# A change to a kernel

A Trainium2 kernel in raw Bass. Each change is traced through the code before it is run; then its result is given, and at the end why.

## The inputs

From the reference program:

~~~python
D_MODEL = 1024
BATCH = 1
SEQ = 512
DEPTH = 1
MEM_LEN = 256
HEAD_DIM = 64
ATTN_WIDTH = D_MODEL // 2
N_Q_HEADS = ATTN_WIDTH // HEAD_DIM
N_KV_HEADS = N_Q_HEADS // 4
Q_PER_KV = N_Q_HEADS // N_KV_HEADS
WINDOW = 128
BLOCK = 128
CONV_CH = D_MODEL // 4
CONV_WIDTH = 31
MEM_WIDTH = D_MODEL // 4
N_MEM_HEADS = MEM_WIDTH // HEAD_DIM
MIX_WIDTH = ATTN_WIDTH + CONV_CH + MEM_WIDTH
ROPE_THETA = 500000.0
ROPE_DIM = HEAD_DIM // 4
D_FF = 256 * math.ceil(8 * D_MODEL / 3 / 256)
EPS = 1e-6
Q_COLS = N_Q_HEADS * HEAD_DIM
KV_COLS = N_KV_HEADS * HEAD_DIM
GLU_COLS = 2 * CONV_CH
MQ_COLS = N_MEM_HEADS * HEAD_DIM
IN_COLS = Q_COLS + 2 * KV_COLS + GLU_COLS + MQ_COLS
SPLITS = [Q_COLS, Q_COLS + KV_COLS, Q_COLS + 2 * KV_COLS, Q_COLS + 2 * KV_COLS + GLU_COLS]
DEPTH_2 = 2
N_MIXERS = 2
N_HEADS = 16
N_KV_HEADS_2 = 4
GROUP = N_HEADS // N_KV_HEADS_2
IDX_HEADS = 8
IDX_DIM = 64
TOPK_MAX = 256
Q_BLOCK = 128
ROPE_THETA_2 = 10000.0
CONV_WIDTH_2 = 3
NORM_EPS = 1e-6
def setup_inputs(seed=0):
    out = dict(first_inputs(seed))
    for name, value in second_inputs(seed + 1).items():
        if name != "x":
            out[name + "_2"] = value
    return out
def setup_inputs(seed=0):
    import zlib
    import numpy as np
    out = dict(_drawn_inputs(seed))
    spreads = {}
    factors = {'g_q': 7.972,
     'g_k': 7.877,
     'sinks': 64.0,
     'b_dw': 3.859,
     'g_conv_ln': 2.918,
     'b_conv_ln': 8.0,
     'g_mem': 8.0,
     'g_mq': 8.0,
     'g_mk': 8.0,
     'norm1_g_2': 4.602,
     'norm2_g_2': 7.299,
     'attn_q_norm_g_2': 8.0,
     'attn_k_norm_g_2': 8.0,
     'idx_k_ln_g_2': 8.0,
     'idx_k_ln_b_2': 8.0}
    for name, (base, spread) in spreads.items():
        noise = np.random.default_rng([zlib.crc32(name.encode()), seed]).standard_normal(out[name].shape)
        drawn = base * np.exp(spread * noise) if base else spread * noise
        out[name] = __import__('jax').numpy.asarray(drawn.astype(out[name].dtype))
    for name, factor in factors.items():
        out[name] = (out[name] * factor).astype(out[name].dtype)
    return out
~~~

## The kernel

This version passes the check below. Parts that the changes do not touch are left out, as marked.

~~~python
from contextlib import ExitStack
import math
import numpy as np
import concourse.bass as bass
from concourse import mybir
ALU = mybir.AluOpType
ACT = mybir.ActivationFunctionType
F32 = mybir.dt.float32
F32R = mybir.dt.float32r
BF16 = mybir.dt.bfloat16
I32 = mybir.dt.int32
AX_X = mybir.AxisListType.X
P = 128
T = 512
# ... lines 15 to 19 left out
TT = T // P
# ... lines 21 to 24 left out
LEAD = 3
# ... lines 26 to 29 left out
ADA = 512
# ... lines 31 to 60 left out
class Marks:
    def __init__(self, sem, keys):
        self.sem, self.keys, self.given = sem, list(keys), 0
        self.value = {k: n + 1 for n, k in enumerate(self.keys)}
        assert len(self.value) == len(self.keys)
    def at(self, key):
        assert self.keys[self.given] == key, (key, self.keys[self.given])
        self.given += 1
        return self.sem
def build(nc, A, out):
    ctx = ExitStack()
    with ctx:
        def sem(name):
            return ctx.enter_context(nc.semaphore(name))
# ... lines 75 to 91 left out
        (matsA, _, qnA, ropA, memx, mh_hi, mh_lo, qA, kA, vA, mq, mk, mv, _, glu, conv, sig, pA, pTA, hsA, hrA,
         ident16A, mask16A, qscA, qnsA, osbA) = stage_memory([
            ("matsA", NMATS, F32), ("roomA", 2 * P, F32), ("qnA", 2 * T, F32), ("ropA", 2 * T, F32), ("memx", KC * M, F32), ("mh_hi", KC * M, F32R), ("mh_lo", KC * M, F32R),
            ("qA", 4 * T, F32), ("kA", T, F32), ("vA", TT * 2 * HV, F32), ("mq", 2 * T, F32), ("mk", 2 * M, F32),
# ... lines 96 to 99 left out
        _, outA_lo, outA_hi = stage_memory([("under_outA", 4 * P, F32), ("outA_lo", KC * T, F32R), ("outA_hi", KC * T, F32R)])
        (matsB, _, qB, kB, vB, qi, ki, _, dmask, score, relu, pB, pTB, qnB, hsB, hrB, ropB, kraw,
         ident16B, mask16B, qscB, qnsB, osbB) = \
            stage_memory([
                ("matsB", NMATS, F32), ("roomB", 2 * P, F32), ("qB", 8 * T, F32), ("kB", 2 * T, F32), ("vB", TT * 4 * HV, F32),
                ("qi", 4 * T, F32), ("ki", T, F32), ("roomB2", 2 * T, F32), ("dmask", 9 * P, BF16),
                ("score", 9 * P, F32), ("relu", 2 * T, F32), ("pB", 4 * T, F32),
                ("pTB", 4 * T, F32), ("qnB", 2 * T, F32), ("hsB", 2 * T, F32), ("hrB", T, F32), ("ropB", 2 * T, F32),
                ("kraw", T, F32), ("ident16B", P, BF16), ("mask16B", 2 * P, BF16), ("qscB", 64, F32), ("qnsB", 64, F32),
                ("osbB", 4 * P, F32)])
        _, ada_turned = stage_memory([("under_turned", 42 * T, F32), ("ada_turned", ADA, F32)])
        _, raw2_hi, raw2_lo = stage_memory([("under_raw2", 28 * T, F32), ("raw2_hi", KC * T, F32R), ("raw2_lo", KC * T, F32R)])
        zc, _, c_sb, tap, y_hi, y_lo = stage_memory([
# ... lines 113 to 123 left out
        token_std = keep("token_std", TT)
        token_rstd = keep("token_rstd", TT)
# ... lines 126 to 131 left out
        wi = keep("wi", TT * 8)
        spare = keep("spare", 1)
        ada_four = keep("ada_four", ADA // P)
        ada_room = nc.dram_tensor("ada_room", (P, 4 * TT), F32).ap()
        ada_part, ada_back = wi[:, 0:4 * TT], wi[:, 4 * TT:8 * TT]
        tab_one, tab_two, tab_sin, tab_cos = (ada_raw[:, n * T:(n + 1) * T] for n in range(4))
        def bank(n):
            return ps[:, n * T:(n + 1) * T]
# ... lines 140 to 144 left out
        def f32(ap):
            return ap.bitcast(F32)
# ... lines 147 to 149 left out
        PAIRS_A = [("win", j, b) for j in range(4) for b in range(TT)] + [("mem", j, b) for j in range(2) for b in range(TT)]
        PAIRS_B = [("dsa", j, b) for b in range(TT) for j in range(8)]
        TILES_A = ["g0", "a0", "kA", "g1", "a1", "vA", "qA0", "qA1", "qA2", "qA3", "mq0", "mq1",
                   "mk0", "mk1", "mv0", "mv1"]
        TILES_B = ["ki", "wi", "qi0", "qi1", "qi2", "qi3", "vB0", "vB1", "kB0", "kB1"] + [f"qB{t}" for t in range(8)]
        first_job, at = {}, 0
        for stage, count in (("ffn0", UP_JOBS + DOWN_JOBS), ("mixA", len(TILES_A)), ("outA", KC),
                             ("ffn1", UP_JOBS + DOWN_JOBS), ("mixB", len(TILES_B)), ("outB", KC),
# ... lines 158 to 234 left out
        HEADS = [t for t in TILES_A + TILES_B if has_norm(t) or has_rope(t)]
# ... lines 236 to 238 left out
        def step_of_rope(t):
            if t == "ki":
                return 6
            at = (TILES_A if t in TILES_A else TILES_B).index(t)
# ... lines 243 to 246 left out
        ROPES = [t for tiles in (TILES_A, TILES_B) for m in range(len(tiles) + 4) for t in ropes_at(tiles, m)]
# ... lines 248 to 259 left out
        h_roped = Marks(sem("h_roped"), ROPES)
        def ring_of(t):
            mine = [u for u in RINGED if (u in TILES_A) == (t in TILES_A)]
            return mine, mine.index(t)
# ... lines 264 to 270 left out
        def turned(t):
            if t == "qB7":
# ... lines 273 to 281 left out
        def norm_columns(t, which):
            n = [u for u in NORMS if (u in TILES_A) == (t in TILES_A)].index(t)
            hr, count = (hrA if t in TILES_A else hrB), (2 * MT if t[:2] == "mk" else 2 * TT)
            return hr[:, which * 64 + n * 8:which * 64 + n * 8 + count]
        evac = Marks(sem("evac"), [t for t in TILES_A + TILES_B if is_token_major(t) or t == "ki" or t[0] == "g"])
        TURNED = [t for t in TILES_A + TILES_B if is_token_major(t)]
        v_turned = Marks(sem("v_turned"), TURNED)
        v_done = Marks(sem("v_done"), TURNED)
        def tile_bank(t):
            if t in TILES_B:
                return bank(TILES_B.index(t) % 4)
            m = TILES_A.index(t)
# ... lines 294 to 303 left out
        QUERIES = [t for t in TILES_A if is_query(t)], [t for t in TILES_B if is_query(t)]
        PAIRS = PAIRS_A + PAIRS_B
        HALVES = [pair + (half,) for pair in PAIRS for half in range(2)]
        GROUPS = [("a", n) for n in range(len(PAIRS_A) // 2)] + [("b", n) for n in range(len(PAIRS_B) // 2)]
# ... lines 308 to 311 left out
        def group_of(pair):
            return GROUPS[PAIRS.index(pair) // 2]
        def first_pair(group):
            return PAIRS[2 * GROUPS.index(group)]
        def group_places(low, group):
            kind, j, b = first_pair(group)
            turned = bank(7)[:, 0:2 * P]
            if kind == "dsa":
                return ((h_lo if low else h_hi)[:, j * T:(j + 2) * T].rearrange("p (k t) -> p k t", k=2)
                        [:, :, b * P:(b + 1) * P], turned.rearrange("p (k t) -> p k t", k=2))
            return (oA_lo if low else oA_hi)[j if kind == "win" else 6 + j][:, b * P:(b + 2) * P], turned
        def scores_of(pair, n):
            s = 2 * (PAIRS.index(pair) % 2)
            return ps[:, s * T:(s + 2) * T].rearrange("p (h k) -> p h k", h=2)[:, :, 0:n]
        def small2(what, pair):
            at = 4 * what + 2 * (PAIRS.index(pair) % 2)
            return small[:, at:at + 2]
        def small4(what, group):
            at = 16 + 16 * what + 4 * (GROUPS.index(group) % 4)
            return small[:, at:at + 4]
        u_score = Marks(sem("u_score"), PAIRS)
        u_masked = Marks(sem("u_masked"), [p for p in PAIRS if masked_by_dve(p)])
        u_max = Marks(sem("u_max"), PAIRS)
        u_scaled = Marks(sem("u_scaled"), [p for p in PAIRS if p[0] == "win"])
        u_negmax = Marks(sem("u_negmax"), PAIRS)
        u_exp = Marks(sem("u_exp"), HALVES)
        u_turned = Marks(sem("u_turned"), PAIRS)
        u_pt_act = Marks(sem("u_pt_act"), PAIRS)
        SINKS = [g for g in GROUPS if first_pair(g)[0] == "win"]
        s_shift = Marks(sem("s_shift"), [p for p in PAIRS if p[0] == "win"])
        s_exp = Marks(sem("s_exp"), SINKS)
        s_sum = Marks(sem("s_sum"), SINKS)
        o_out = Marks(sem("o_out"), GROUPS)
# ... lines 345 to 353 stand in the diff
        i_sum = Marks(sem("i_sum"), IDX)
        TOPS = []
        for b in range(1, TT):
            TOPS += [(b, "tri")] + [(b, r, s) for r in range(ROUNDS) for s in ("max", "take")] + [(b, "mask")]
        top = Marks(sem("top"), TOPS)
        ROUND_LIST = [(b, r) for b in range(1, TT) for r in range(ROUNDS)]
        TOPS_AT = {8: (0, 1), 9: (4, 1), 10: (5, 2), 11: (4, 1), 12: (0, 2), 13: (3, 0), 14: (3, 0), 15: (3, 0), 16: (3, 0),
                   17: (1, 0)}
        TOP_EARLY = sum(before + between for before, between in TOPS_AT.values())
        TAPS_AT = {2: 3, 3: 3, 4: 6, 5: 6, 6: 5, 7: 6, 8: 3, 9: 5, 10: 5, 11: 5, 12: 4}
        LATE_TAPS = 2 * CONV_A - sum(TAPS_AT.values())
        LEAVES_BANK = [CONV_A - 1, CONV_A - LATE_TAPS - 1]
        def index_slot(m, part):
            at = 4 * (m - 6) + 2 * part - 2
            return IDX[max(at, 0):at + 2] if 0 <= at < len(IDX) else []
        def index_step(m):
            return index_slot(m, 0) + index_slot(m, 1)
        starts = {1: 0, 2: 2 * P, 3: 5 * P}
        TAB = ["ang", "turns", "whole", "r1p", "r1", "r2p", "r2", "r3p", "r3", "clamp"]
        d_conv = Marks(sem("d_conv"), [(t, c) for c in range(2) for t in range(CONV_A)])
        d_misc = Marks(sem("d_misc"),
# ... lines 375 to 386 left out
        def query_column(pair):
            kind, j, b = pair
            return (j + 4 if kind == "mem" else j) * 2 * TT + b * 2
        def turned_and_kept(pair, pT, width):
            n, at = keys_of(pair), 2 * (PAIRS.index(pair) % 2) * width
# ... lines 392 to 396 left out
        def after(eng, marks, key):
            eng.wait_ge(marks.sem, marks.value[key])
# ... lines 399 to 403 left out
        def _(sp):
# ... lines 405 to 439 left out
            def swap_halves(t):
                if t in TILES_A:
                    sp.wait_ge(swaps_cleared, 1)
                if t in RINGED:
# ... lines 444 to 446 left out
                    if t == "qB7":
# ... lines 448 to 453 left out
                for head in range(0, P, HD):
                    for to, of in ((head, head + half), (head + half, head)):
                        sp.dma_start(turned(t)[to:to + half, :], straight(t)[of:of + half, :]).then_inc(rot_sem(t)[0], 16)
            def mixer(tiles, mix, last, weights):
                J = first_job[mix]
                for j in range(len(tiles) + KC):
                    if j < len(tiles):
                        width = KC * 8 if tiles[j] == "wi" else WT
                        if tiles is TILES_B and j in (4, 5):
# ... lines 463 to 466 left out
                    due = [t for t in tiles if has_rope(t) and j == tiles.index(t) + {"q": 7, "k": 10 if t == "ki" else 9}[t[0]]]
# ... lines 468 to 472 left out
            mixer(TILES_B, "mixB", "outB", "w_mix_b")
# ... lines 474 to 482 left out
        def _(pool):
# ... lines 484 to 506 left out
            def split(first):
# ... lines 508 to 510 left out
                for half in range(2):
                    at = slot * WT + half * WT // 2
                    low = pool.tensor_tensor(w_lo[:, at:at + WT // 2], w_raw[:, at:at + WT // 2],
                                             f32(w_hi[:, at:at + WT // 2]), ALU.subtract)
                low.then_inc(w_lo_done, 1)
            def tables(which, positions, freq, turn):
                pool.wait_ge(ada_sum_done, 8 * ADA_PER_FFN * turn + 4)
                if turn == 2:
                    after(pool, h_roped, "qA3")
# ... lines 520 to 531 left out
                pool.tensor_scalar(tab_two, tab_two, ROUNDER, None, ALU.subtract).then_inc(did("whole"), 1)
                for part, step, before in ((PI_A, "r1", "whole"), (PI_B, "r2", "r1"), (PI_C, "r3", "r2")):
                    stands(before)
                    pool.tensor_scalar(tab_sin, tab_two, part, None, ALU.mult).then_inc(did(step + "p"), 1)
                    stands(step + "p")
                    pool.tensor_tensor(tab_one, tab_one, tab_sin, ALU.subtract).then_inc(did(step), 1)
# ... lines 538 to 541 left out
            for j in range(LEAD):
                split(first_job["mixA"] + j)
            pool.wait_ge(x_done, 16)
            pool.memset(pTA[:, :], 0.0)
            pool.memset(pA[:, T:2 * T], 0.0).then_inc(swaps_cleared, 1)
            pool.dma_start(memx[:, :], A["mem"]).then_inc(stage_in, 16)
            pool.dma_start(matsA[:, :], A["mats"]).then_inc(stage_in, 16)
            def halve_memory(part, done, before):
                after(pool, g_misc, before)
                pool.tensor_tensor(qA[:, 0:part * M], qA[:, 0:part * M], qA[:, part * M:2 * part * M], ALU.add)\
                    .then_inc(g_misc.at(done), 1)
            for j in range(LEAD, len(TILES_A) + KC):
                split(first_job["mixA"] + j)
                if j == 5:
                    pool.wait_ge(stage_in, 32)
                    pool.tensor_tensor(qA[:, :], memx[:, :], memx[:, :], ALU.mult).then_inc(g_misc.at("mem_sq"), 1)
                    halve_memory(4, "mem_sum4", "mem_sq")
                if j == 6:
                    halve_memory(2, "mem_sum2", "mem_sum4")
                    halve_memory(1, "mem_sum", "mem_sum2")
                if j == 11:
                    after(pool, a_misc, "mem_hi")
                    for k in range(4):
                        low = pool.tensor_tensor(chunk(mh_lo, k), chunk(memx, k), f32(chunk(mh_hi, k)), ALU.subtract)
                    low.then_inc(mem_low, 1)
            after(pool, h_roped, "qA3")
            ada_steps(1)
            tables("tabB", "positions_2", col("freq_b"), 2)
            for j in range(LEAD):
                split(first_job["mixB"] + j)
            pool.wait_ge(x_done, 32)
            pool.dma_start(matsB[:, :], A["mats"]).then_inc(stage_in, 16)
            for j in range(LEAD, len(TILES_B) + KC):
                if j == 9:
                    after(pool, h_roped, "qi3")
                if j == 10:
                    after(pool, i_sum, (1, 5))
                if j == 11:
                    after(pool, i_sum, (2, 1))
                if 15 <= j <= 20:
# ... lines 582 to 587 stand in the diff
            def product(ready, dest, pairs, first, last):
                for n, ((s_hi, s_lo), (m_hi, m_lo)) in enumerate(pairs):
                    if ready:
                        ready(n)
                    pe.matmul(dest, s_hi, m_hi, start=first and n == 0, stop=False)
                    pe.matmul(dest, s_hi, m_lo, start=False, stop=False)
                    mm = pe.matmul(dest, s_lo, m_hi, start=False, stop=last and n == len(pairs) - 1)
                return mm
            def weights(first, k, width=P):
                at = (first % RING) * WT + k * width
                return w_hi[:, at:at + width], w_lo[:, at:at + width]
            def take(first, i=0, step=4):
                pe.wait_ge(w_lo_done, i * step + (first + 1 + RING))
            def moving(k, lo=0, width=T):
                return h_hi[:, k * T + lo:k * T + lo + width], h_lo[:, k * T + lo:k * T + lo + width]
            def norm_total(n):
                pe.wait_ge(ss_done, (KC + 1) * (n + 1))
                for b in range(TT):
                    mm = pe.matmul(bank(6)[:, b:b + 1], ssum[:, b * P:(b + 1) * P], ones[:, 0:1], start=True, stop=True)
                mm.then_inc(total_done, 1)
            def idle(count):
                for _ in range(count):
                    pe.matmul(bank(7)[:, 0:P], ones[:, :], ones[:, :], start=True, stop=True)
            def norm_spread(n):
# ... lines 612 to 614 left out
                for b in range(TT):
# ... lines 616 to 618 left out
            def first_two(js, n, pairs=1):
# ... lines 620 to 627 left out
                for pair in range(pairs):
                    last = pair == pairs - 1
# ... lines 630 to 644 left out
            def ffn(n):
                J = first_job[f"ffn{n}"]
                N = 2 * n
                def up(i, first=False, normed_first=None):
# ... lines 649 to 659 left out
                    for s in range(2 * RAW_PAIRS.get(N, 1) if first else 2 if normed_first == 0 else 0, 4):
# ... lines 661 to 663 left out
                        ready = (lambda k: pe.wait_ge(h_lo_done, N * KC + k + 1)) if s == normed_first else None
                        product(ready, bank(s), [(weights(J + s, k), moving(k)) for k in range(KC)], True, True)\
# ... lines 666 to 674 left out
                        c0, c1 = DOWN_CUTS[part], DOWN_CUTS[part + 1]
                        product(None, bank(4 + tile),
                                [(weights(js, c - c0), (chunk(hid_hi, c), chunk(hid_lo, c))) for c in range(c0, c1)],
                                part == 0, part == 3).then_inc(job_done, 1)
                up(0, True, 2)
                if n == 0:
                    up(1, False, 0)
                with pe.Fori(2 if n == 0 else 1, FC // 2) as i:
                    up(i)
                with pe.Fori(0, KC // 2) as i:
                    down(i)
            def project(stage, r, ready_sem, ready, hi, lo):
                J = first_job[stage]
                with pe.Fori(0, KC // 4) as i:
                    for s in range(4):
                        pe.wait_ge(x_done, i * 4 + (8 * r + s - 3))
                        take(J + s, i)
                        chunk_ready = (lambda k: pe.wait_ge(ready_sem, ready - KC + k + 1)) if s == 0 else None
                        product(chunk_ready, bank(s), [(weights(J + s, k), (hi[k], lo[k])) for k in range(KC)],
                                True, True)\
                            .then_inc(job_done, 1)
# ... lines 696 to 701 stand in the diff
                        mm.then_inc(job_done, 1)
            def out_rest(stage, r, hi, lo):
                J = first_job[stage]
                for s in range(2, KC):
                    pe.wait_ge(x_done, 8 * r + s - 3)
                    take(J + s)
                    product(None, bank(s % 4), [(weights(J + s, k), (hi[k], lo[k])) for k in range(KC)], True, True)\
                        .then_inc(job_done, 1)
            def freed(tiles, m):
                if m < 4:
                    return
                t = tiles[m - 4] if tiles is TILES_B else tiles[{4: 1, 5: 0}.get(m, m - 2)]
                if is_token_major(t):
                    after(pe, v_done if tiles is TILES_B else evac, t)
                elif t == "ki" or t[0] == "g":
                    after(pe, evac, t)
                elif t[0] == "a":
                    after(pe, glu_done, t)
                elif is_query(t) or t[:2] == "qi":
                    after(pe, h_scaled, t)
                else:
                    after(pe, h_gained, t)
            def tile_job(tiles, stage, m, n_norm, between):
# ... lines 725 to 727 left out
                ready = (lambda k: pe.wait_ge(h_lo_done, n_norm * KC + k + 1)) if m == 2 else None
# ... lines 729 to 732 left out
                for k in range(KC):
                    if ready:
                        ready(k)
# ... lines 736 to 746 left out
            def turn_tile(tiles, m):
# ... lines 748 to 752 left out
                rows, blocks = (8 if t == "wi" else P), (MT if t[:2] == "mv" else TT)
# ... lines 754 to 757 left out
            def head_sum(t, mats):
# ... lines 759 to 761 left out
                if is_query(t):
# ... lines 763 to 766 left out
                    q = QUERIES[t[1] == "B"].index(t)
                    for b in range(TT):
                        at = q * 2 * TT + b * 2
# ... lines 770 to 777 left out
                for b in range(MT if t[:2] == "mk" else TT):
# ... lines 779 to 782 left out
            def head_spread(t):
# ... lines 784 to 788 left out
                elif h_normed.value[t] > 1:
                    after(pe, h_normed, h_normed.keys[h_normed.value[t] - 2])
                rstd = norm_columns(t, 1)
                for b in range(MT if t[:2] == "mk" else TT):
# ... lines 793 to 797 left out
            def attention(pairs, score, turn, values, sums, std, beside_exp):
                for u in range(len(pairs) + 5):
                    if u == 2:
                        after(pe, a_misc, std)
                        after(pe, u_score, pairs[1])
                        idle(beside_exp)
                    if u < len(pairs):
                        score(pairs[u])
                    if 2 <= u < len(pairs) + 2:
                        turn(pairs[u - 2])
                    if 3 <= u < len(pairs) + 3:
                        values(pairs[u - 3])
                    if u >= 5 and u % 2 == 1:
                        group_turn(group_of(pairs[u - 4]))
                    sums(u)
            def pair_score(pair, q_of, k_of, ident, mask):
                X, n = PAIRS.index(pair), keys_of(pair)
                if X >= 2 and PAIRS[X - 2][0] in ("dsa", "win", "mem"):
                    after(pe, u_exp, PAIRS[X - 2] + (1,))
                to = scores_of(pair, n)
                for half in range(2):
                    rows = slice(half * HD, (half + 1) * HD)
                    mm = pe.matmul(to[:, half, :], q_of(rows), k_of(rows), start=True, stop=mask is None)
                if mask is not None:
                    for half in range(2):
                        mm = pe.matmul(to[:, half, :], ident, mask, start=False, stop=True)
# ... lines 824 to 830 left out
            def pair_turn(pair, p, width, mats):
                X, n = PAIRS.index(pair), keys_of(pair)
                if X >= 1:
                    kept_before(PAIRS[X - 1])
                for half, to in enumerate(turned_places(pair)):
                    after(pe, u_exp, pair + (half,))
                    at = (2 * (X % 2) + half) * width
                    for c in range(n // P):
                        mm = pe.transpose(to[:, c * P:(c + 1) * P], p[:, at + c * P:at + (c + 1) * P], mats[:, 0:P])
                mm.then_inc(u_turned.at(pair), 1)
            def kept_before(pair):
                after(pe, u_pt_act, pair)
            def pair_values(pair, pT, width, values_of):
                X, n = PAIRS.index(pair), keys_of(pair)
                group = group_of(pair)
                G = GROUPS.index(group)
                kept_before(pair)
                if X % 2 == 0 and G >= 1:
                    after(pe, o_norm, GROUPS[G - 1])
                for half in range(2):
                    at = (2 * (X % 2) + half) * width
                    slot = 2 * (X % 2) + half
                    vs = values_of(half)
                    for c, v in enumerate(vs):
                        mm = pe.matmul(bank(6)[:, slot * HV:(slot + 1) * HV], pT[:, at + c * P:at + (c + 1) * P], v,
                                       start=c == 0, stop=c == len(vs) - 1)
                if X % 2 == 1:
                    mm.then_inc(o_out.at(group), 1)
            def group_turn(group):
# ... lines 860 to 866 stand in the diff
                    mm = pe.transpose(bank(7)[:, c * P:(c + 1) * P], osb[:, at:at + P], mats[:, 0:P])
                mm.then_inc(o_turned.at(group), 1)
            pe.wait_ge(job_done, RING)
            idle(30)
            pe.wait_ge(prep, 1)
            ffn(0)
            first_two(first_job["mixA"], 1)
            pe.wait_ge(stage_in, 32)
            def betweenA(m, part):
                if part == 0 and m >= 2 and TILES_A[m - 2] in h_normed.value:
                    head_spread(TILES_A[m - 2])
                if part == 0 and is_token_major(TILES_A[m - 1]):
                    turn_tile(TILES_A, m - 1)
                if part == 0 and has_norm(TILES_A[m - 1]):
                    head_sum(TILES_A[m - 1], matsA)
                if part == 0 and m == 6:
                    after(pe, g_misc, "mem_sum")
                    for q in range(MT):
                        mm = pe.matmul(bank(7)[:, 64 + q:65 + q], qA[:, q * P:(q + 1) * P], ones[:, 0:1],
                                       start=True, stop=True)
                    mm.then_inc(p_misc.at("mem_total"), 1)
# ... lines 888 to 897 left out
            def sumsA(u):
# ... lines 899 to 903 left out
                if LATE_TAPS + 9 <= u < LATE_TAPS + 9 + TT:
# ... lines 905 to 908 left out
                    if b == TT - 1:
                        mm.then_inc(p_misc.at("conv_var"), 1)
                if u == len(PAIRS_A) + 2:
                    out_chunk("outA", 0, oA_hi, oA_lo, ("a", 1), True)
                    after(pe, d_misc, "conv_rstd")
                    for b in range(TT):
# ... lines 915 to 920 left out
            def scoreA(pair):
                kind, j, b = pair
                if PAIRS_A.index(pair) == 1:
                    after(pe, d_conv, (LEAVES_BANK[1], 1))
                if b == 0 and kind == "win":
                    after(pe, h_roped, f"qA{j}")
# ... lines 927 to 955 left out
            def index_pair(pair):
                I = IDX.index(pair[0])
                if I == 0:
                    after(pe, h_roped, "ki")
                if pair[0][0] == 1:
                    after(pe, h_roped, f"qi{pair[0][1] // 2}")
# ... lines 962 to 967 left out
            def betweenB(m, part):
                if part == 0 and m == 5:
                    head_spread("ki")
                if part == 0 and TILES_B[m - 2] in h_normed.value and m > 4:
                    head_spread(TILES_B[m - 2])
# ... lines 973 to 976 left out
                if part == 1 and m == 3:
                    turn_tile(TILES_B, 1)
                if part == 0 and is_token_major(TILES_B[m - 1]) and m > 2:
                    turn_tile(TILES_B, m - 1)
                if part == 0 and has_norm(TILES_B[m - 1]):
                    head_sum(TILES_B[m - 1], matsB)
# ... lines 983 to 986 left out
            for m in range(2, len(TILES_B)):
                tile_job(TILES_B, "mixB", m, 3, betweenB)
            betweenB(len(TILES_B), 0)
            def scoreB(pair):
                _, j, b = pair
                n = (b + 1) * P
                if b == 0:
                    after(pe, h_roped, f"qB{j}")
# ... lines 995 to 1000 left out
            def valuesB(pair):
                _, j, b = pair
                pair_values(pair, pTB, T, lambda half: [vB[:, ((j // 4) * 2 * TT + 2 * q + half) * HV:
                                                           ((j // 4) * 2 * TT + 2 * q + half + 1) * HV]
# ... lines 1005 to 1010 left out
            after(pe, h_scaled, "qB7")
# ... lines 1012 to 1020 left out
            for i in range(2):
                for q in range(0 if i else 2, 12):
                    ready = (lambda k: pe.wait_ge(h_lo_done, 5 * KC + k + 1)) if (i, q) == (0, 2) else None
                    pe.wait_ge(role_done[(q - 4) % 3], i * 4 + ((q - 4) // 3 + 3))
                    take(J + q, i, 12)
                    product(ready, bank(q % 4), [(weights(J + q, k), moving(k)) for k in range(KC)], True, True)\
# ... lines 1027 to 1030 left out
        def _(act):
            def split(first, i, step):
# ... lines 1033 to 1035 left out
                act.activation(chunk(w_hi, slot, WT), chunk(w_raw, slot, WT), ACT.Copy).then_inc(w_hi_done, 1)
            def lead(first, i=0, step=4):
                if first + LEAD < JOBS or step > 4:
                    split(first + LEAD, i, step)
# ... lines 1040 to 1044 left out
            def raw_high(j, gain, n=0):
                act.activation(raw_halves(n)[0][:, bass.ds(j * T, T)], x[:, bass.ds(j * T, T)], ACT.Copy, scale=gain[:, bass.ds(j, 1)])\
                    .then_inc(raw_hi_done, 1)
            def norm(n, shift):
                if n == 0:
                    split(RAW[n] + LEAD, 0, 4)
# ... lines 1051 to 1053 left out
                act.activation(token_std[:, :], bank(6)[:, 0:TT], ACT.Sqrt, bias=tiny[:, 0:1], scale=1.0 / D)\
                    .then_inc(std_done, 1)
                if n:
                    split(RAW[n] + LEAD, 0, 4)
# ... lines 1058 to 1078 left out
            def ffn(n, shift, next_gain=None):
                norm(2 * n, shift)
                J = first_job[f"ffn{n}"]
                def up(i, first=False):
                    for s in range(4):
# ... lines 1084 to 1086 left out
                        elif not (first and s == 0):
# ... lines 1088 to 1092 left out
                        elif first and s % 2 == 0 and u < RAW_PAIRS.get(2 * n, 0):
# ... lines 1094 to 1099 left out
                        elif s % 2 == 0:
# ... lines 1101 to 1103 left out
                        else:
                            act.wait_ge(hid_done, i * 2 + (F + 3))
                            act.activation(hid_hi[:, bass.ds(i * (2 * T) + u * T, T)], chunk(tmp, 2 + u), ACT.Copy)\
                                .then_inc(hid_hi_done, 1)
                def down(i, last):
                    for s in range(8):
                        if not (last and s >= 8 - LEAD):
                            split(J + UP_JOBS + s + LEAD, i, 8)
# ... lines 1112 to 1143 left out
            def head_scale(t, gain, dest):
                if t in RINGED and before_in_ring(t):
                    after(act, h_sin, before_in_ring(t))
                act.activation(dest, tile_bank(t), ACT.Copy, scale=gain).then_inc(h_scaled.at(t), 1)
            def head_gain(t, gain, dest):
# ... lines 1149 to 1151 left out
                act.activation(dest, tile_bank(t)[:, 0:W], ACT.Copy, scale=gain).then_inc(h_gained.at(t), 1)
            def keep_tile(t, m, dest, scale=1.0):
                after(act, v_turned, t)
                of = turn_bank(t)[:, 0:{"mv": M, "wi": TT * 8}.get(t[:2], T)]
                if t != "wi":
                    of = of.rearrange("p (h d) -> p h d", d=HD)
                act.activation(dest, of, ACT.Copy, scale=scale).then_inc(v_done.at(t), 1)
# ... lines 1159 to 1168 left out
                act.activation(std, bank(4)[:, at:at + std.shape[-1]], ACT.Sqrt, bias=tiny[:, 0:1], scale=1.0 / HD)\
                    .then_inc(h_std.at(t), 1)
            def exp_pair(pair, p, width, qsc):
                X, n = PAIRS.index(pair), keys_of(pair)
                after(act, u_negmax, pair)
                after_nth(act, u_turned, X - 2)
                q = query_column(pair)
                for half in range(2):
                    at = (2 * (X % 2) + half) * width
                    act.activation(p[:, at:at + n], scores_of(pair, n)[:, half, :], ACT.Exp,
                                   bias=small2(1, pair)[:, half:half + 1], scale=qsc[:, q + half:q + half + 1])\
                        .then_inc(u_exp.at(pair + (half,)), 1)
            def keep_turned(pair, pT, width):
                X, n = PAIRS.index(pair), keys_of(pair)
                after(act, u_turned, pair)
                after_nth(act, o_out, X // 2 - 1)
                act.activation(*turned_and_kept(pair, pT, width), ACT.Copy).then_inc(u_pt_act.at(pair), 1)
            def sink_exp(group):
                after(act, s_shift, PAIRS[2 * GROUPS.index(group) + 1])
                act.activation(small4(0, group), small4(0, group), ACT.Exp).then_inc(s_exp.at(group), 1)
            def group_high(group):
# ... lines 1190 to 1195 stand in the diff
                        keep_turned(pairs[u - 2], pT, width)
                    if u < len(pairs):
                        exp_pair(pairs[u], p, width, qsc)
                        if u % 2 and pairs[u][0] == "win":
                            sink_exp(group_of(pairs[u]))
                    if u >= 5 and u % 2 == 1:
                        group_high(group_of(pairs[u - 4]))
                    others(u)
            act.wait_ge(consts_in, 16)
            act.activation(c_act[:, :], col("c", 0, KC), ACT.Silu).then_inc(prep, 1)
            act.activation(sink8[:, :], col("sinks", 0, 8), ACT.Copy).then_inc(a_misc.at("sink8"), 1)
            def first_high(w):
                act.wait_ge(w_in[w], 16)
                act.activation(chunk(w_hi, w, WT), chunk(w_raw, w, WT), ACT.Copy).then_inc(w_hi_done, 1)
            first_high(0)
            for j in range(KC):
                act.wait_ge(x_in[j], 16)
                raw_high(j, col("g_ffn1", 0, KC))
                if j in (0, 4):
                    first_high(1 + j // 4)
                square_x(0, j, j % 2)
# ... lines 1217 to 1226 left out
            for m in range(2, len(TILES_A) + 1):
# ... lines 1228 to 1233 left out
                elif t == "kA":
                    head_gain(t, col("g_k"), straight(t))
                elif t[:2] == "mk":
                    head_gain(t, col("g_mk"), chunk(mk, int(t[2]), M))
                elif t in ("vA", "mv0", "mv1"):
# ... lines 1239 to 1242 left out
                    act.activation(features_of(t), tile_bank(t)[:, 0:T if t == "vA" else M], ACT.Copy)\
                        .then_inc(evac.at(t), 1)
                elif t == "g1":
# ... lines 1246 to 1251 left out
                if t == "vA":
                    keep_tile(t, m - 1, values_place(vA, 0, 2 * TT))
# ... lines 1254 to 1259 left out
                if m == 9:
                    after(act, d_misc, ("mem", KC - 1))
                    act.activation(mh_hi[:, :], memx[:, :], ACT.Copy).then_inc(a_misc.at("mem_hi"), 1)
                if m == 13:
                    query_std("A", 8 * len(QUERIES[0]))
            def conv_part(u):
# ... lines 1266 to 1269 left out
                if u == 25:
                    after(act, p_misc, "conv_var")
                    act.activation(hrA[:, 32:32 + TT], bank(5)[:, 0:TT], ACT.Sqrt, bias=tiny[:, 0:1], scale=1.0 / (2 * P))\
# ... lines 1273 to 1278 left out
                if u == 27:
                    for c in range(2):
                        after(act, a_misc, f"conv_y{c}")
                        act.activation(oA_hi[4 + c], chunk(conv, c), ACT.Copy).then_inc(g_hi.at(f"c{c}"), 1)
# ... lines 1283 to 1292 left out
            for m in range(2, len(TILES_B) + 1):
                t = TILES_B[m - 1]
# ... lines 1295 to 1299 left out
                elif t[:2] == "kB":
                    head_gain(t, col("g_k2"), straight(t))
                elif t == "wi":
# ... lines 1303 to 1305 left out
                else:
                    act.activation(features_of(t), tile_bank(t), ACT.Copy).then_inc(evac.at(t), 1)
                if m < len(TILES_B):
# ... lines 1309 to 1314 left out
                if t[:2] == "vB":
                    keep_tile(t, m - 1, values_place(vB, int(t[2]) * 2 * TT, 2 * TT))
# ... lines 1317 to 1320 left out
                for b, h in index_step(m):
                    n = (b + 1) * P
                    I = IDX.index((b, h))
# ... lines 1324 to 1334 left out
            for i in range(2):
                for q in range(12):
# ... lines 1337 to 1342 left out
                    elif role == 0:
                        act.wait_ge(job_done, i * 12 + (J + q + 1 + RING))
                        act.wait_ge(z_done, i * 4 + (l + 1))
                        act.activation(chunk(c_sb, l % 2), bank(q % 4), ACT.Copy).then_inc(c_done, 1)
                    if role == 2:
                        act.wait_ge(y_done, i * 4 + (l + 3))
                        act.activation(y_hi[:, bass.ds(i * (4 * T) + l * T, T)], chunk(tap, l % 2), ACT.Copy).then_inc(y_hi_done, 1)
# ... lines 1350 to 1352 left out
        def _(dve):
            def split(first, i=0, step=4):
                slot = first % RING
                dve.wait_ge(w_hi_done, i * step + (first + 1))
                dve.tensor_tensor(chunk(w_lo, slot, WT), chunk(w_raw, slot, WT), f32(chunk(w_hi, slot, WT)),
                                  ALU.subtract).then_inc(w_lo_done, 1)
            def lead(first, i=0, step=4):
                if first + LEAD < JOBS or step > 4:
                    split(first + LEAD, i, step)
# ... lines 1362 to 1374 left out
            def raw_low(r, j, gain):
                hi, lo = raw_halves(r)
                dve.wait_ge(raw_hi_done, j + (KC * r + 1))
                dve.scalar_tensor_tensor(lo[:, bass.ds(j * T, T)], x[:, bass.ds(j * T, T)], gain[:, bass.ds(j, 1)],
                                         f32(hi[:, bass.ds(j * T, T)]), ALU.mult, ALU.subtract).then_inc(raw_lo_done, 1)
# ... lines 1380 to 1391 left out
            def norm(n, gain, shift):
                if n == 0:
                    split(RAW[n] + LEAD)
                dve.wait_ge(std_done, n + 1)
                dve.reciprocal(token_rstd[:, :], token_std[:, :]).then_inc(rstd_done, 1)
                if n not in (0, 1, 3):
                    split(RAW[n] + LEAD)
# ... lines 1399 to 1410 left out
                for k in range(KC + 1):
# ... lines 1412 to 1420 left out
                    if k:
                        dve.wait_ge(h_hi_done, KC * n + k)
                        dve.scalar_tensor_tensor(chunk(h_lo, k - 1), chunk(tmp, (k - 1) % ring), shift[:, k - 1:k],
                                                 f32(chunk(h_hi, k - 1)), ALU.add, ALU.subtract)\
# ... lines 1425 to 1439 left out
            def ffn(n, gain, shift, gates, next_gain=None):
# ... lines 1441 to 1453 left out
                def hidden_low(i, u):
                    dve.wait_ge(hid_hi_done, i * 2 + (n * FC + u + 1))
                    at = bass.ds(i * (2 * T) + u * T, T)
                    dve.tensor_tensor(hid_lo[:, at], chunk(tmp, 2 + u), f32(hid_hi[:, at]), ALU.subtract)\
# ... lines 1458 to 1471 left out
                def up(i, modulation, first=False, totals=False):
                    for s in range(4):
# ... lines 1474 to 1476 left out
                        elif not (first and s == 0):
# ... lines 1478 to 1488 left out
                        elif raw and s % 2 == 0:
# ... lines 1490 to 1492 left out
                        elif raw:
# ... lines 1494 to 1506 left out
                        elif s % 2:
# ... lines 1508 to 1515 left out
                def down(i, last):
                    for s in range(8):
                        if last and n in (1, 2) and 8 - LEAD <= s < 10 - LEAD:
                            shift_through(2 * n + 1, s - (8 - LEAD))
                        if not (last and (n != 2 and s >= 8 - LEAD or s == 7)):
                            split(J + UP_JOBS + s + LEAD, i, 8)
# ... lines 1522 to 1528 left out
                        if last and n == 2 and s == 7:
                            split(J + UP_JOBS + s + LEAD, i, 8)
# ... lines 1531 to 1551 left out
            def project(stage, r, gates, next_gain):
                J = first_job[stage]
                clear_sum(r)
                for i in range(KC // 4):
                    for s in range(4):
                        if stage == "outC" or i * 4 + s + LEAD >= KC:
                            if i * 4 + s + LEAD == KC:
                                dve.wait_ge(w_lo_done, J + KC + RING)
                            if r >= 4 and i * 4 + s + LEAD in (KC, KC + 1):
                                shift_through(r, i * 4 + s + LEAD - KC)
# ... lines 1562 to 1587 left out
            def head_rope(t, rop, dest):
                before = ROPES.index(t) - 1
                after(dve, h_scaled if t in RINGED else h_normed, t)
                after_nth(dve, h_roped, before)
# ... lines 1592 to 1595 left out
                dve.tensor_tensor(dest, chunk(rop, 0), chunk(rop, 1), ALU.add).then_inc(h_roped.at(t), 1)
# ... lines 1597 to 1605 left out
            def pair_max(pair, qns):
# ... lines 1607 to 1623 left out
                group, second = group_of(pair), PAIRS.index(pair) % 2
# ... lines 1625 to 1629 left out
                dve.tensor_tensor(small4(0, group)[:, 2 * second:2 * second + 2], sink, shift, ALU.add)\
                    .then_inc(s_shift.at(pair), 1)
            def keep_turned(pair, pT, width):
                X = PAIRS.index(pair)
# ... lines 1634 to 1636 left out
            def group_norm(group, osb):
                G = GROUPS.index(group)
                out_ = bank(6)[:, 0:4 * HV].rearrange("p (u d) -> p u d", d=HV)
                total, inverse = small4(0, group), small4(1, group)
                after(dve, o_out, group)
                if first_pair(group)[0] == "win":
                    after(dve, s_exp, group)
                    dve.tensor_tensor(total, total, out_[:, :, HD:HV].rearrange("p u d -> p (u d)"), ALU.add)\
                        .then_inc(s_sum.at(group), 1)
                    after(dve, s_sum, group)
                    dve.reciprocal(inverse, total).then_inc(o_inv.at(group), 1)
                else:
                    dve.reciprocal(inverse, out_[:, :, HD:HV].rearrange("p u d -> p (u d)")).then_inc(o_inv.at(group), 1)
                after(dve, o_inv, group)
                after_nth(dve, o_turned, G - 2)
                dve.tensor_tensor(osb[:, (G % 2) * 2 * P:(G % 2 + 1) * 2 * P].rearrange("p (u d) -> p u d", d=HD),
                                  out_[:, :, 0:HD], inverse.unsqueeze(2).to_broadcast([P, 4, HD]), ALU.mult)\
                    .then_inc(o_norm.at(group), 1)
            def group_low(group):
                after(dve, g_hi, group)
                to, of = group_places(True, group)
                high, _ = group_places(False, group)
                dve.tensor_tensor(to, of, f32(high), ALU.subtract).then_inc(g_lo.at(group), 1)
            def attention(pairs, qns, pT, width, osb, others):
                for u in range(len(pairs) + 5):
                    if u < len(pairs):
# ... lines 1663 to 1669 stand in the diff
            dve.memset(tiny[:, 0:1], EPS).then_inc(w_lo_done, RING)
            dve.memset(tiny[:, 1:2], math.pi / 2).then_inc(hid_done, 2)
            dve.memset(top8[:, 5:6], 0.0).then_inc(hid_lo_done, 2)
            dve.memset(top8[:, 6:7], 0.0).then_inc(tap_done, 4)
            dve.memset(top8[:, 7:8], 0.0).then_inc(y_lo_done, 2)
            dve.memset(flat[:, 0:KC], 0.0).then_inc(ada_sum_done, 4)
            dve.memset(flat[:, KC:2 * KC], 0.5).then_inc(ada_turn_done, 1)
            dve.memset(flat[:, 2 * KC:3 * KC], 1.0).then_inc(ada_done, 1)
            dve.memset(top8[:, 0:1], 0.0).then_inc(x_done, KC)
            dve.memset(top8[:, 1:2], 0.0).then_inc(c_done, 2)
            dve.memset(top8[:, 2:3], 0.0).then_inc(z_done, 2)
            dve.memset(top8[:, 3:4], 0.0).then_inc(y_done, 2)
            none, half, whole = (flat[:, n * KC:(n + 1) * KC] for n in range(3))
            clear_sum(0)
            dve.wait_ge(consts_in, 16)
            split(0)
            for j in range(KC):
                raw_low(0, j, col("g_ffn1", 0, KC))
                if j in (0, 4):
                    split(1 + j // 4)
                sum_x(0, j, j % 2)
# ... lines 1691 to 1713 left out
            for m in range(2, len(TILES_A) + 1):
                t = TILES_A[m - 1]
                if t == "a0":
# ... lines 1717 to 1722 left out
                    ones_beside(vA, 2 * TT)
# ... lines 1724 to 1753 left out
            def conv_part(u):
# ... lines 1755 to 1764 left out
                if u == 26:
                    after(dve, a_misc, "conv_std")
                    dve.reciprocal(hrA[:, 64 + 32:64 + 32 + TT], hrA[:, 32:32 + TT]).then_inc(d_misc.at("conv_rstd"), 1)
# ... lines 1768 to 1771 left out
                if u == 28:
                    for c in range(2):
                        after(dve, g_hi, f"c{c}")
                        dve.tensor_tensor(oA_lo[4 + c], chunk(conv, c), f32(oA_hi[4 + c]), ALU.subtract)\
                            .then_inc(g_lo.at(f"c{c}"), 1)
# ... lines 1777 to 1786 left out
            def index_sum(b, h):
                n = (b + 1) * P
                I = IDX.index((b, h))
# ... lines 1790 to 1814 left out
            ones_beside(vB, 4 * TT).then_inc(d_misc.at("onesB"), 1)
            narrow("B", matsB, ident16B, mask16B)
            done = 0
            for m in range(2, len(TILES_B) + 1):
# ... lines 1819 to 1822 left out
                n = "ki" if m == 4 else TILES_B[m - 2]
# ... lines 1824 to 1827 left out
                for r in ropes_at(TILES_B, m):
                    head_rope(r, ropB, ki[:, :] if r == "ki" else
# ... lines 1830 to 1841 left out
            def topB(u):
                if u == 1:
                    head_rope("qB7", ropB, chunk(qB, 7))
# ... lines 1845 to 1854 left out
            for i in range(2):
                for q in range(12):
# ... lines 1857 to 1886 left out
                    if role == 2:
# ... lines 1888 to 1892 left out
                        dve.tensor_tensor(y_lo[:, at], y, f32(y_hi[:, at]), ALU.subtract).then_inc(y_lo_done, 1)
# ... lines 1894 to 1988 left out
~~~

## The check

Each version is built for the chip and then run in the instruction-level simulator with its race detector on. The run must end, and the outputs must be finite and agree with the reference within bounds. A version can fail by a data race, a semaphore race, a deadlock, NaN or inf, wrong values, a read of memory that it has not written, or a refusal by the build. The simulator fills memory that was never written with NaN and refuses most reads of bytes that still belong to an earlier tile.

## Change 1, to the kernel above

~~~diff
--- before.py
+++ after.py
@@ -345,9 +345,16 @@
         o_inv = Marks(sem("o_inv"), GROUPS)
         o_norm = Marks(sem("o_norm"), GROUPS)
         o_turned = Marks(sem("o_turned"), GROUPS)
+        def low_by_pool(group):
+            return group[0] == "b" and first_pair(group)[2] < TT - 1
+        def kept_turned(group):
+            at = (GROUPS.index(group) % 2) * T
+            return ropB[:, at:at + 2 * P]
+        g_kept = Marks(sem("g_kept"), [g for g in GROUPS if low_by_pool(g)])
+        g_low = Marks(sem("g_low"), [g for g in GROUPS if low_by_pool(g)])
         G_ORDER = GROUPS[:len(PAIRS_A) // 2] + ["c0", "c1"] + GROUPS[len(PAIRS_A) // 2:]
         g_hi = Marks(sem("g_hi"), G_ORDER)
-        g_lo = Marks(sem("g_lo"), G_ORDER)
+        g_lo = Marks(sem("g_lo"), [g for g in G_ORDER if not (g in GROUPS and low_by_pool(g))])
         IDX = [(b, h) for b in range(1, TT) for h in range(8)]
         i_score = Marks(sem("i_score"), IDX)
         i_relu = Marks(sem("i_relu"), IDX)
@@ -582,6 +589,13 @@
                     after(pool, h_roped, f"qB{j - 15}")
                 split(first_job["mixB"] + j)
             after(pool, h_roped, "qB7")
+            for group in GROUPS:
+                if low_by_pool(group):
+                    after(pool, g_kept, group)
+                    to, _ = group_places(True, group)
+                    high, _ = group_places(False, group)
+                    kept = kept_turned(group).rearrange("p (k t) -> p k t", k=2)
+                    pool.tensor_tensor(to, kept, f32(high), ALU.subtract).then_inc(g_low.at(group), 1)
             ada_steps(2)
         @block.tensor
         def _(pe):
@@ -696,6 +710,8 @@
             def out_chunk(stage, k, hi, lo, ready, first=False, last=False):
                 J = first_job[stage]
                 after(pe, g_lo, ready)
+                if ready == ("b", 12):
+                    after(pe, g_low, ("b", 11))
                 for s in range(2):
                     mm = product(None, bank(s), [(weights(J + s, k), (hi[k], lo[k]))], first, last)
                     if last:
@@ -860,7 +876,9 @@
                 G = GROUPS.index(group)
                 osb, mats = (osbA, matsA) if group[0] == "a" else (osbB, matsB)
                 after(pe, o_norm, group)
-                if G >= 1:
+                if G >= 1 and low_by_pool(GROUPS[G - 1]):
+                    after(pe, g_kept, GROUPS[G - 1])
+                elif G >= 1:
                     after(pe, g_lo, GROUPS[G - 1])
                 for c in range(2):
                     at = (2 * (G % 2) + c) * P
@@ -1190,6 +1208,13 @@
                 after(act, o_turned, group)
                 to, of = group_places(False, group)
                 act.activation(to, of, ACT.Copy).then_inc(g_hi.at(group), 1)
+                if low_by_pool(group):
+                    if group == ("b", 0):
+                        after(act, h_roped, "qB7")
+                    before = [g for g in GROUPS[:GROUPS.index(group)] if low_by_pool(g)]
+                    if len(before) >= 2:
+                        after(act, g_low, before[-2])
+                    act.activation(kept_turned(group), bank(7)[:, 0:2 * P], ACT.Copy).then_inc(g_kept.at(group), 1)
             def attention(pairs, p, width, pT, qsc, others):
                 for u in range(len(pairs) + 5):
                     if 2 <= u < len(pairs) + 2:
@@ -1663,7 +1688,7 @@
                         pair_max(pairs[u], qns)
                     if u >= 4 and u % 2 == 0 and u - 4 < len(pairs):
                         group_norm(group_of(pairs[u - 4]), osb)
-                    if u >= 6 and u % 2 == 0:
+                    if u >= 6 and u % 2 == 0 and not low_by_pool(group_of(pairs[u - 6])):
                         group_low(group_of(pairs[u - 6]))
                     others(u)
             dve.memset(ones[:, :], 1.0).then_inc(job_done, RING)
~~~

### Trace

1. The hunks, in order.
 - Setup: `low_by_pool`, `kept_turned` (256 columns of `ropB` at 0 or T=512), new semaphores `g_kept` and `g_low`; `g_lo` loses the pool groups.
 - Pool: before `ada_steps(2)`, a loop that waits on `g_kept`, subtracts from the kept copy into `h_lo`, and increments `g_low`.
 - PE `out_chunk`: when `ready == ("b", 12)`, also waits for `g_low` of ("b", 11).
 - PE `group_turn`: waits for `g_kept` of the previous group in place of `g_lo` when that group belongs to Pool.
 - ACT `group_high`: waits on `qB7`, then on `g_low` two pool groups back, and copies bank 7 into `ropB`.
 - DVE `attention`: skips `group_low` for those groups.

2. Which groups are meant? `PAIRS_A` has 16 + 8 = 24 pairs, so 12 groups. `PAIRS_B` has 4 × 8 = 32 pairs, so 16 groups, with b = n // 4. `first_pair(group)[2] < 3` selects ("b", 0) to ("b", 11). The "a" groups stop at the first test. `g_lo` then goes from the "a" and c keys to ("b", 12), matching the DVE skip, so the key order in `Marks.at` holds. `g_kept` and `g_low` each have 12 keys, taken in order by ACT and Pool.

3. Are the operands legal? GpSimd cannot touch PSUM, as the Trainium skill states. Here Pool reads `ropB` and `h_hi` and writes `h_lo`, all SBUF; bank 7 is read by ACT. `kept_turned(...)` is rearranged to [P, 2, 128], like the "dsa" places. The ACT copy is 256 columns to 256 columns. The operands are legal.

4. Is `ropB` free when ACT writes it? `head_rope` uses `chunk(rop, 0)` and `chunk(rop, 1)`; its last B user is `qB7`, in `topB` at u == 1. ACT waits for `h_roped` of `qB7` before ("b", 0), handled at u = 5. Slots alternate by G % 2 with G = 12 + n, so b0 takes slot 0, b1 slot 1, and b2 slot 0 again. At b2, `before` is [b0, b1] and `before[-2]` is b0, so ACT waits until Pool has finished b0. That closes the buffer reuse, provided Pool gets there.

5. Is bank 7 protected? ACT performs the high copy and then the kept copy on its strict FIFO. PE's `group_turn` waits for `g_kept` of the previous group before transposing again, and DVE no longer reads bank 7 for these groups. For ("b", 13) and later, the previous group is ("b", 12) and on, so `g_lo` applies. The bank is covered.

6. When does Pool reach its new loop? It stands after `for j in range(LEAD, len(TILES_B) + KC)` and after the wait on `qB7`. `TILES_B` has 1 + 1 + 4 + 2 + 2 + 8 = 18 entries and `KC` is 8 (1024 / 128), so j runs from 3 to 25. Values 18 to 25 split the eight outB jobs 0 to 7. Can Pool finish those splits while attention B is still running?

7. The ring size decides this. Its definition is left out, but the loops fix it. PE's `project` runs `for s in range(4)` inside `Fori(0, KC // 4)` and reads `weights(J + s, k)`, whose slot is `(first % RING) * WT`, constant over i. DVE's `split(first, i, step=4)` likewise uses a constant slot. Jobs four apart therefore share a slot, and `RING` divides 4. The ring is at most four slots. So outB job 4 uses the slot of outB job 0.

8. When is outB job 0's slot free? `out_chunk` multiplies `weights(J + s, k)` for s = 0 and 1 over successive k. Only `if last:` reaches `mm.then_inc(job_done, 1)`. Jobs 0 and 1 thus hold their slots until the last chunk. Pool's split for j = 22 (outB job 4) writes `w_lo` in that same slot, after job 4's `w_raw` and `w_hi` have replaced job 0's. The opening lines of Pool's `split` are left out, but those writes cannot precede PE's last read of job 0 without destroying weights in the passing kernel. Pool must therefore sit at j = 22 until outB job 0 is done. DVE's `dve.wait_ge(w_lo_done, J + KC + RING)` in `project` agrees that the split of all eight jobs is finished elsewhere, during the output projection.

9. Follow the new dependency.
 - Pool at j = 22 needs outB job 0 done, which needs the PE `out_chunk` calls.
 - The chunk with `ready == ("b", 12)` waits for `g_low` of ("b", 11), value 12.
 - `g_low` is incremented only in Pool's new loop, behind j = 22 to 25 in Pool's program.
 - Each therefore waits for the other.

10. The stop comes earlier still. ACT runs `group_high` at odd u from 5: b0 at u = 5, b1 at u = 7, b2 at u = 9. At b2 it executes `after(act, g_low, before[-2])`, which needs `g_low` ≥ 1. Pool is still in its split loop, so `g_low` is 0. ACT stops with b2's `g_hi` done but its kept copy not issued. `g_kept` stays at 2. PE's `group_turn` for b3 waits for `g_kept` of b2 and stops. Later exps on ACT are never issued, so no outB chunk completes. Nothing releases Pool.

11. Could Pool run far enough by chance? Jobs j = 18 to 21 reuse slots of finished mixB tiles, so they can pass. Job j = 22 cannot, on any schedule, since it needs PE work that lies after all of attention B. Each engine keeps its program order here, so the cycle does not depend on timing.

12. Remaining places: the delay of `ada_steps(2)` does not matter before this stop. In the layout `ropB` may overlap other stages' memory, but its new reads would precede outB through the `g_low` wait.

13. Weighing: slot reuse, bank 7 and operands close. The certain fault is the cycle between Pool's outB splits and its subtraction loop, met first by ACT at group ("b", 2). The forecast is a deadlock.

Verdict before the run: it deadlocks (chance of passing: 5 in 100).

### Result

The version deadlocked.

~~~text
DeadlockException: Deadlock detected!
simulate(): machine quiescent with 9 timeline(s) still parked — deadlock:
  Core 0: ACT waits for PL, PL waits for ACT.
  The program has branches, so an instruction said to be still to come may never run.
  Core 0: ACT is stuck at I-8123 (Activation, kernel.py:1217): g_low (Sem196) is 0 and must be >= 1. PL I-1278 (TensorTensor, kernel.py:598) would add 1, but comes 16 instructions after I-1257, where PL is stuck; 11 more instructions would add to it.
  Core 0: PL is stuck at I-1257 (EventSemaphore, just before kernel.py:520): w_hi_done (Sem114) is 197 and must be >= 198. ACT I-8343 (Activation, kernel.py:1054) would add 1, but comes 141 instructions after I-8123, where ACT is stuck; 68 more instructions would add to it.
  Core 0: SP is stuck at I-454 (DMACopy, kernel.py:415): w_lo_done (Sem115) is 201 and must be >= 202. PL I-1259 (TensorTensor, kernel.py:520) would add 1, but comes 2 instructions after I-1257, where PL is stuck; 92 more instructions would add to it.
  Core 0: DVE is stuck at I-11171 (TensorReduce, kernel.py:1643): u_score (Sem180) is 36 and must be >= 37. PE I-4463 (Matmult, kernel.py:839) would add 1, but comes 16 instructions after I-4443, where PE is stuck; 19 more instructions would add to it.
  Core 0: PE is stuck at I-4443 (EventSemaphore, just before kernel.py:855): u_pt_
~~~

## Trying a fix

Step 10 found it: ACT waits for `g_low` at 0, while PL's subtraction, I-1278, stands behind its outB splits. Step 8's j = 22 is likely one late: `w_hi_done` 197 against 198 fits j = 21. The subtractions must precede that split; the PE line is cut.

~~~diff
--- before.py
+++ after.py
@@ -588,13 +588,15 @@
                 if 15 <= j <= 20:
                     after(pool, h_roped, f"qB{j - 15}")
+                if j == LEAD + len(TILES_B):
+                    after(pool, h_roped, "qB7")
+                    for group in GROUPS:
+                        if low_by_pool(group):
+                            after(pool, g_kept, group)
+                            to, _ = group_places(True, group)
+                            high, _ = group_places(False, group)
+                            kept = kept_turned(group).rearrange("p (k t) -> p k t", k=2)
+                            pool.tensor_tensor(to, kept, f32(high), ALU.subtract).then_inc(g_low.at(group), 1)
                 split(first_job["mixB"] + j)
             after(pool, h_roped, "qB7")
-            for group in GROUPS:
-                if low_by_pool(group):
-                    after(pool, g_kept, group)
-                    to, _ = group_places(True, group)
-                    high, _ = group_places(False, group)
-                    kept = kept_turned(group).rearrange("p (k t) -> p k t", k=2)
-                    pool.tensor_tensor(to, kept, f32(high), ALU.subtract).then_inc(g_low.at(group), 1)
             ada_steps(2)
         @block.tensor
~~~

`LEAD + len(TILES_B)` is 21. Pool then serves all twelve groups before the split that needs ACT's work after attention. Splits 18 to 20 stay ahead, so `out_chunk` has jobs 0 and 1, and SP can load job 24 and swap `qB7`. Each `g_kept` needs only attention and earlier `g_low` counts. The risk is a race in left-out lines that relied on DVE's dropped waits, or an overlap of `ropB`; a pass is likely. Chance of passing: 82 in 100.

The patched version passed the check.

The run confirms that placing the twelve subtractions before split j = 21 removes the cycle and bares no race in `ropB` or behind DVE's dropped waits; the patched version was not run on a chip. The patch cures the fault and keeps all of the change: only splits 21 to 25 now stand behind the subtractions. That j = 21 is the stop was inferred from the counts, since Pool's opening split lines are left out. That ACT makes the high half of that job only after attention rests on left-out lines as well: the message shows only that it comes 141 instructions after ACT's stop at ("b", 2).

## Why change 1 failed

The rule comes from the code and the message: an engine takes its instructions in program order, so an increment behind a blocked wait cannot arrive until that wait passes. Before the change DVE ran `group_low` inside its own attention loop, ahead of the output projection. A chip would hang too (not run): the Trainium skill's page on debugging hangs names unsatisfiable semaphore waits as a cause.

The trace in hindsight. The forecast was right, but by a partly wrong link. Step 10 decided it: ACT at ("b", 2) needs `g_low` ≥ 1, as reported.

Step 8, "Pool must therefore sit at j = 22 until outB job 0 is done", names the wrong stop, and it rested on left-out lines of Pool's `split`: by the counts Pool sits at j = 21, on ACT's `w_hi_done`, and never reaches j = 22. Step 9 builds its cycle on "Pool at j = 22 needs outB job 0 done"; the run does not contradict that need, but it stops before it. Step 11, "Jobs j = 18 to 21 reuse slots of finished mixB tiles, so they can pass", is false: only 18 to 20 pass.

Step 10, "PE's `group_turn` for b3 waits for `g_kept` of b2 and stops", is false: 36 scores are done, so PE is at u = 11 and stops in `pair_turn`, likely on `u_pt_act` of pair 8, before that turn.

Step 12's overlap of `ropB` was a guess; the patched version keeps that buffer and passes.

To carry over. When work that another engine waits on is appended to an in-order engine's program, check every wait ahead of it, weight splits included, for increments that can come, directly or through other engines, only after the waiting engine has passed its own wait.
